# A change to a kernel

A Trainium2 kernel in Tile. Each change is traced through the code before it is run; then its result is given, and at the end why.

## The inputs

From the reference program:

~~~python
D_MODEL = 1024
BATCH = 1
SEQ = 1024
DEPTH = 2
CTX_LEN = 256
GRID_W = 64
D_MIX = D_MODEL
D_SSD = D_MIX // 2
SSD_HEAD_DIM = 64
SSD_HEADS = D_SSD // SSD_HEAD_DIM
SSD_GROUPS = 2
SSD_HPG = SSD_HEADS // SSD_GROUPS
SSD_STATE = 128
SSD_CONV = 3
SSD_CHUNK = 128
D_S5 = D_MIX - D_SSD
S5_CH = 16
S5_GROUPS = D_S5 // S5_CH
S5_STATE = 64
FFN_CONV = 3
D_FF = 2816
XBC_DIM = D_SSD + 2 * SSD_GROUPS * SSD_STATE
D_PROJ = D_SSD + XBC_DIM + 2 * SSD_HEADS + D_S5
NORM_EPS = 1e-6
kernel_name = 'hybrid_bidir_ssd_s5_flow_block'
~~~

The reference program's inputs, by name, type and shape:

~~~text
x: float32 [1, 1024, 1024]
c: float32 [1, 1024]
ctx: float32 [1, 256, 1024]
c_ctx: float32 [1024]
w_ada: float32 [2, 1024, 6144]
b_ada: float32 [2, 6144]
g_pre_mix: float32 [2, 1024]
g_post_mix: float32 [2, 1024]
g_pre_ffn: float32 [2, 1024]
g_post_ffn: float32 [2, 1024]
w_in: float32 [2, 1024, 2064]
ssd_conv_w: float32 [2, 3, 1024]
ssd_conv_b: float32 [2, 1024]
ssd_dt_bias: float32 [2, 2, 8]
ssd_a_log: float32 [2, 2, 8]
ssd_d: float32 [2, 8]
ssd_norm_g: float32 [2, 512]
s5_a_re: float32 [2, 2, 32, 64]
s5_a_im: float32 [2, 2, 32, 64]
s5_log_dt: float32 [2, 2, 32]
s5_b_re: float32 [2, 32, 64, 16]
s5_b_im: float32 [2, 32, 64, 16]
s5_c_re: float32 [2, 32, 16, 64]
s5_c_im: float32 [2, 32, 16, 64]
s5_d: float32 [2, 512]
s5_glu_w: float32 [2, 512, 512]
s5_glu_b: float32 [2, 512]
w_out: float32 [2, 1024, 1024]
ffn_w_up: float32 [2, 1024, 5632]
ffn_conv_w: float32 [2, 3, 5632]
ffn_conv_b: float32 [2, 5632]
ffn_w_down: float32 [2, 2816, 1024]
~~~

## The kernel

This version passes the check below. Parts that the changes do not touch are left out, as marked.

~~~python
import itertools
import math
from contextlib import ExitStack
import concourse.bass as bass
import concourse.tile as tile
from concourse import mybir
from concourse._compat import with_exitstack
F32 = mybir.dt.float32
F32R = mybir.dt.float32r
I32 = mybir.dt.int32
AF = mybir.ActivationFunctionType
OP = mybir.AluOpType
AX = mybir.AxisListType
P = 128
D = 1024
KT = D // P
SEQ = 1024
CTX = 256
TOK = SEQ + CTX
DEPTH = 2
# ... lines 21 to 27 left out
CA = TOK // 8 + GAP
# ... lines 29 to 34 left out
def dap(t, offset, dims):
    return bass.AP(tensor=t.tensor, offset=t.offset + offset, ap=[list(d) for d in dims])
class Queue:
    def __init__(self, kern, eng):
        self.kern, self.eng, self.last = kern, eng, None
    def __getattr__(self, name):
        f = getattr(self.eng, name)
        def call(*a, **k):
            i = f(*a, **k)
            if self.last is not None:
                self.kern.order(i, self.last)
            self.tail = i
            return i
        return call
class Ahead:
    def __init__(self, todo):
        self.todo, self.ready = list(todo), []
    def fetch(self):
        if self.todo:
            self.ready.append(self.todo.pop(0)())
    def __call__(self, fetch=True):
        if not self.ready:
            self.fetch()
        w = self.ready.pop(0)
# ... lines 59 to 64 stand in the diff
        self.dff = I["ffn_w_down"].shape[1]
        self.pe, self.sp = Queue(self, tc.nc.tensor), Queue(self, tc.nc.sync)
        self.bg, self.fg, self.late, self.flags, self.fgn, self.ytb = [], [], [], set(), 1, 2
        self.hold = None
        self.pause = False
    def pools(self):
        tc, ctx = self.tc, self.ctx
        self.const = ctx.enter_context(tc.tile_pool(name="const", bufs=1))
        self.par = ctx.enter_context(tc.tile_pool(name="par", bufs=2))
        self.tiny = ctx.enter_context(tc.tile_pool(name="tiny", bufs=1))
        self.wp = ctx.enter_context(tc.tile_pool(name="wp", bufs=2))
        self.act = ctx.enter_context(tc.tile_pool(name="act", bufs=1))
        self.units, self.unit_of = list(range(33)), {}
        self.psm = ctx.enter_context(tc.tile_pool(name="psm", bufs=4, space=bass.MemoryType.PSUM))
        self.pss = ctx.enter_context(tc.tile_pool(name="pss", bufs=4, space=bass.MemoryType.PSUM))
        self.dram = ctx.enter_context(tc.tile_pool(name="dram", bufs=1, space=bass.MemoryType.DRAM))
    def pool(self, name, bufs=1, **kw):
        return self.tc.tile_pool(name=name, bufs=bufs, reuse_waits="tile", **kw)
    def tick(self, n=1):
        for _ in range(n):
            late, self.late = self.late, []
            for k, f in late:
                if k:
                    self.late.append((k - 1, f))
                else:
                    f()
            for _ in range(self.fgn):
                while self.fg and next(self.fg[0], StopIteration) is StopIteration:
                    self.fg.pop(0)
            while self.bg and not self.pause:
                it = self.bg.pop(0)
                if next(it, StopIteration) is not StopIteration:
                    self.bg.append(it)
                    break
    def defer(self, k, f):
        self.late.append((k, f))
    def flush(self):
        while self.late:
            k, f = self.late.pop(0)
# ... lines 104 to 108 left out
    def flag(self, name, it):
        self.flags.add(name)
        def run():
            yield from it
# ... lines 113 to 115 left out
        return self.pss.tile([P, 512], F32, name=name, tag="ps")
# ... lines 117 to 133 left out
    def vexp(self, out, x, shape, pool=None):
# ... lines 135 to 150 left out
        s1, s2 = mk("ve_s1", I32), mk("ve_s2", I32)
# ... lines 152 to 154 left out
        v.tensor_scalar(s1, h, 127.0, 8388608.0, op0=OP.add, op1=OP.mult)
        v.tensor_scalar(s2, k, 127.0, 8388608.0, op0=OP.add, op1=OP.mult)
        v.scalar_tensor_tensor(q, q, 1.0, s1.bitcast(F32), op0=OP.add, op1=OP.mult)
        v.tensor_tensor(out, q, s2.bitcast(F32), op=OP.mult)
# ... lines 159 to 196 left out
    def s5_tables(self, l, pool, pa):
        nc, I = self.nc, self.I
        v = nc.vector
        lam = self.par.tile([P, 2, 3, 32], F32, name="lam", bufs=1)
        pw = pool.tile([P, 2, 9, 32], F32, name="pw")
# ... lines 202 to 204 left out
        if True:
            if True:
# ... lines 207 to 217 left out
                step = pa.tile([32, 2], F32, name="step")
# ... lines 219 to 262 left out
                fr = pa.tile([P, 2, 32], F32, name="fr")
# ... lines 264 to 284 left out
        T = dict(lam=lam, wt=self.dram.tile([P, GP, 2, 2, P], F32, name=f"wt{l}"),
# ... lines 286 to 293 left out
    def s5_tabw(self, l, T, par, pool, engs, G=2, nb=2, lag=0):
        nc = self.nc
        pw, nC, bb, dcol = par
        def put(w, e, d):
            for i in range(0, G, 2):
                ps = self.psum()
                for g in range(2):
                    for j in range(2):
                        self.pe.transpose(ps[:, (2 * g + j) * P:(2 * g + j + 1) * P],
                                          w[j][:, i + g].rearrange("p k c -> p (k c)"), self.ident)
                ws = pool.tile([P, 2, 2 * P], F32, name="ws", bufs=3 if lag else 1)
                nc.scalar.copy(ws.rearrange("p g n -> p (g n)"), ps)
                g0 = G * e + i
                self.defer(1, lambda ws=ws, g0=g0: self.sp.dma_start(
                    T["wt"][:, g0:g0 + 2, d].rearrange("p g j n -> p g (j n)"), ws))
# ... lines 309 to 319 left out
    def s5_tabc(self, l, T, par, pool, engs, G=2, nb=2, lag=0):
        nc, v = self.nc, self.nc.vector
        pw, nC, bb, dcol = par
# ... lines 323 to 336 left out
        def put(cc, bd, q, d, e):
            if e == 0:
                st["pk"] = self.psum()
            pk = st["pk"]
            k0 = 1 if d else 0
            for g in range(G):
                i = G * e + g
                for j in range(2):
                    self.pe.matmul(pk[32 * i:32 * i + 32, :P], bd[:, d, j, i].rearrange("p a c -> p (a c)"),
                                   cc[j][:, g, k0:k0 + 8].rearrange("p k c -> p (k c)"),
                                   start=j == 0, stop=j == 1, tile_position=(0, 32 * i))
            if e < 4 // G - 1:
                return
            pkv = pk[:, :P].rearrange("p (k c) -> p k c", c=CH)
            if d == 0:
                kks = st["kks"] = pool.tile([P, 15, CH], F32, name="kks")
                v.tensor_copy(kks[:, 7:15], pkv)
                v.scalar_tensor_tensor(kks[:, 7], self.eye16, dcol[:, q:q + 1], kks[:, 7], op0=OP.mult, op1=OP.add)
            else:
                kks = st["kks"]
                v.tensor_copy(kks[:, 0:7], pkv[:, 0:7])
                v.tensor_tensor(kks[:, 7], pkv[:, 7], kks[:, 7], op=OP.add)
                self.defer(1, lambda: self.sp.dma_start(dap(kk, q * P * 240, [[240, P], [1, 240]]),
                                                        kks.rearrange("p k c -> p (k c)")))
# ... lines 361 to 378 left out
        for _ in range(4 + 4 * lag):
# ... lines 380 to 383 left out
    def s5_inputs(self, T, X, ut, pool):
        nc = self.nc
        nxt = None
        for i in range(9):
            cur, nxt = nxt, []
            if i < 8:
# ... lines 390 to 392 left out
                for g in (2 * i, 2 * i + 1):
                    W = pool.tile([P, 2, 2, P], F32, name="tabW", bufs=3)
# ... lines 395 to 421 left out
        t = pool.tile([P, 2, 4, n], F32, name="sp")
# ... lines 423 to 455 left out
    def s5_save(self, X, xh, d):
        tail = self.sp.tail
# ... lines 458 to 462 left out
    def s5_out(self, T, ut, xh, yd, pool, c0=0):
# ... lines 464 to 466 left out
        for q in range(GP + 2):
            if q < GP:
# ... lines 469 to 475 left out
                H = self.unit(4 * CA).rearrange("p (h d c) -> p h d c", h=2, d=2)
# ... lines 477 to 483 left out
            if q % 4 == 0:
                Y = pool.tile([P, 8, CA], F32, name="Y8")
            r = 2 * (q % 2)
            ps = self.psm.tile([P, 512], F32, name="mm")
# ... lines 488 to 501 left out
    def params(self, l, q):
        nc, I, par = self.nc, self.I, self.par
        v = nc.vector
        pr = self.prs[l] = {}
# ... lines 506 to 515 left out
        ps = self.psum()
# ... lines 517 to 521 left out
        nt = 2 * self.dff // P
        n = 2 * nt
        fc = par.tile([P, 4 * nt], F32, name="fcols")
        fr = [par.tile([P, P], F32, name="frows", tag="rows", bufs=3) for _ in range(2)]
# ... lines 526 to 551 left out
        ps = self.psum()
# ... lines 553 to 557 left out
    def ada(self, l, pr, blocks, n1, ahead, gap=0):
# ... lines 559 to 562 left out
        nb = len(blocks)
        todo = [(i, k) for i in range(nb) for k in range(0, KT, n1)]
        raws, ps = {}, None
        for n in range(len(todo) + ahead):
            if n < len(todo):
                i, k = todo[n]
                if n1 == 1:
                    raw = self.unit(512).unsqueeze(1)
                else:
                    raw = self.wp.tile([P, n1, 512], F32, name="adaw", bufs=1)
# ... lines 573 to 575 left out
            if n >= ahead:
                i, k0 = todo[n - ahead]
                raw = raws.pop(n - ahead)
# ... lines 579 to 591 left out
        ps = self.psum()
# ... lines 593 to 598 left out
    def modvec(self, pr, which, k0=0, k1=KT):
# ... lines 600 to 614 left out
    def split(self, src, nk, n=P, eng=None):
        nc = self.nc
        raw = self.wp.tile([P, KT * P], F32, name="raw")
        hi = self.wp.tile([P, KT * P], F32R, name="whi")
        lo = self.wp.tile([P, KT * P], F32R, name="wlo")
        m = nk * n
        self.sp.last = nc.sync.dma_start(raw[:, :m].rearrange("p (k n) -> p k n", n=n), src)
# ... lines 622 to 625 left out
    def mm3(self, ps, w, a, sl, first=True, last=True):
        mm = self.nc.tensor.matmul
        whi, wlo = w
        for k, (ahi, alo) in enumerate(a):
            mm(ps, whi[:, k], ahi[:, sl], start=first and k == 0, stop=False)
            mm(ps, whi[:, k], alo[:, sl], start=False, stop=False)
            i = mm(ps, wlo[:, k], ahi[:, sl], start=False, stop=last and k == len(a) - 1)
        self.pe.last = i
    def unit(self, n, dt=F32):
        i = self.units.pop(0)
        u = self.act.tile([P, UN], F32, name="unit", tag=f"unit{i}")[:, :n]
        self.unit_of[u.tensor.name] = i
        return u if dt is F32 else u.bitcast(dt)
    def free(self, *ts):
        for t in ts:
            u = self.unit_of.pop(t.tensor.name, None)
            if u is not None:
                self.units.append(u)
    def stats(self, xs, n, pool, bufs=3):
        nc, v = self.nc, self.nc.vector
        tmp = lambda name: pool.tile([P, n], F32, name=name, tag="nt", bufs=bufs)
        acc = tmp("sq")
        nc.scalar.activation(acc, xs[0], AF.Square)
        for x in xs[1:]:
            sq = tmp("sqk")
            nc.scalar.activation(sq, x, AF.Square)
            v.tensor_tensor(acc, acc, sq, op=OP.add)
        nt = n // P
        yield
        ps = self.psum()
        for j in range(nt):
            self.pe.matmul(ps[:, j:j + 1], acc[:, j * P:(j + 1) * P], self.ones[:, 0:1], start=True, stop=True)
        rs = self.tiny.tile([P, 5], F32, name="rs")
        self.rstd(rs[:, :nt], ps[:, :nt], nt, len(xs) * P)
        R = acc
        yield
        for j0 in range(0, nt, 4):
            m = min(4, nt - j0)
# ... lines 664 to 667 left out
            nc.scalar.copy(R[:, j0 * P:(j0 + m) * P], ps[:, :m * P])
        return R
    def segs(self, t0, n):
        c = max(0, min(CTX - t0, n))
        return [(slice(a, b), r) for a, b, r in ((0, c, 1), (c, n, 0)) if a < b]
    def prenorm(self, xs, blk, R, A, B, out, pool, eng=None):
        for k in range(KT):
            out.append(self.split_act(self.normed(xs, k, blk, R, A, B, pool), blk[1], eng))
            yield
    def normed(self, xs, k, blk, R, A, B, pool):
        t0, n, _ = blk
        t = pool.tile([P, n], F32, name="pn_t", tag="nt")
        self.nc.vector.tensor_tensor(t, xs[k], R, op=OP.mult)
        for sl, r in self.segs(t0, n):
            self.nc.scalar.activation(t[:, sl], t[:, sl], AF.Identity, bias=B[:, k, r:r + 1], scale=A[:, k, r:r + 1])
        self.free(xs[k])
        return t
    def halves(self, src, n, out, pool):
        h = n // 2
        v, g = self.nc.vector, self.nc.gpsimd
        lo, hi = slice(0, h), slice(h, n)
        out += [[] for _ in range(7)]
        for k in range(KT // 2):
            b1, b2 = src(k), src(k + 4)
            t12, t34 = self.unit(n), self.unit(n)
            t1, t2, t3, t4 = t12[:, lo], t12[:, hi], t34[:, lo], t34[:, hi]
            g.tensor_tensor(t1, b1[:, hi], b1[:, lo], op=OP.subtract)
            v.tensor_tensor(t3, b2[:, hi], b1[:, hi], op=OP.subtract)
            g.tensor_tensor(t2, b2[:, hi], t1, op=OP.subtract)
            v.tensor_tensor(t4, b2[:, lo], t2, op=OP.subtract)
            for i, t in enumerate((b1[:, lo], t2, t3, t4, t1, b2[:, lo], b2[:, hi])):
                u = self.unit(n, F32R)
                self.nc.scalar.copy(u[:, lo], t)
                (g if i % 2 else v).tensor_tensor(u[:, hi], t, u[:, lo].bitcast(F32), op=OP.subtract)
# ... lines 702 to 735 stand in the diff
        def mul(i):
            ps = self.psm.tile([P, 512], F32, name="mm")[:, :n // 2]
            self.mm3(ps, w[i], b[i], slice(0, n // 2))
# ... lines 739 to 754 stand in the diff
    def postnorm(self, xs, blk, G, pool, save):
        nc, v = self.nc, self.nc.vector
        t0, n, _ = blk
        R = yield from self.stats(xs, n, pool, self.nb)
        for k in range(KT):
            xk = pool.tile([P, n], F32, name="xk", tag="nt")
            self.sp.dma_start(xk, self.xd[:, k, t0:t0 + n])
            v.tensor_tensor(xs[k], xs[k], R, op=OP.mult)
            for sl, r in self.segs(t0, n):
                v.scalar_tensor_tensor(xs[k][:, sl], xs[k][:, sl], G[:, k, r:r + 1], xk[:, sl], op0=OP.mult, op1=OP.add)
            if save:
                self.sp.dma_start(self.xd[:, k, t0:t0 + n], xs[k])
            yield
    def load_block(self, blk, pool, copy):
        t0, n, _ = blk
        xt = pool.tile([P, KT, HB], F32, name="xt", tag="big", bufs=2)
        T = []
        for j in range(n // P):
            tok = t0 + j * P
            for h in range(2):
                t = self.unit(512)
                src = dap(self.I["ctx"], tok * D + 512 * h, [[D, P], [1, 512]]) if tok < CTX else \
                    dap(self.I["x"], (tok - CTX) * D + 512 * h, [[D, P], [1, 512]])
                self.sp.dma_start(t, src)
                T.append(t)
        yield
        for i, t in enumerate(T):
# ... lines 782 to 785 left out
            self.free(t)
            copy(xt[:, 4 * h:4 * h + 4, j * P:(j + 1) * P], ps.rearrange("p (k t) -> p k t", k=4))
            if h:
                yield
        return [xt[:, k] for k in range(KT)]
    def save_block(self, xs, blk):
        t0, n, _ = blk
        for k in range(KT):
            self.sp.dma_start(self.xd[:, k, t0:t0 + n], xs[k])
    def store_out(self, xs, blk, pool):
        nc = self.nc
        t0, n, _ = blk
        for j in range(n // P):
            for h in range(2):
# ... lines 800 to 802 left out
                ob = pool.tile([P, 512], F32, name="ob", tag="nt")
                nc.scalar.copy(ob, ps)
                self.sp.dma_start(dap(self.out, (t0 - CTX + j * P) * D + h * 512, [[D, P], [1, 512]]), ob)
# ... lines 806 to 810 left out
            ps = self.psm.tile([P, 512], F32, name="mm")[:, :n]
# ... lines 812 to 814 left out
    def proj_first(self, ws, a):
        o = [[(t0, n, self.psm.tile([P, 512], F32, name="mm")[:, :n]) for t0, n in BLK0[0][2]] for _ in ws]
# ... lines 817 to 821 left out
        def it(pieces):
# ... lines 823 to 826 left out
    def proj_u(self, w, H, m, blocks, ut, pool):
# ... lines 828 to 835 left out
        def put():
            for g in range(8):
                self.sp.dma_start(dap(ut, (8 * m + g) * CA, [[NG * CA, CH], [CH * NG * CA, T8], [1, CA]]),
                                  ub[g * CH:(g + 1) * CH])
        self.defer(0, put)
    def split_dt(self, l):
        nc, g = self.nc, self.nc.gpsimd
        raw = self.wp.tile([P, KT, 16], F32, name="rawdt", tag="raw")
        self.sp.last = nc.sync.dma_start(raw, self.win(l, 1536, 16))
# ... lines 845 to 854 left out
        for _, t0, n, ps in self.proj(w, H, parts):
# ... lines 856 to 859 left out
        for _, t0, n, ps in self.proj(w, H, parts):
# ... lines 861 to 890 left out
    def proj_conv(self, W, H, i, parts, xbc, pr, halo, pool, pp, src=None):
# ... lines 892 to 918 left out
    def ssd_pre(self, dtT, pr, cumr, keep, pool, S):
        nc, v = self.nc, self.nc.vector
        W = NCH * 16
# ... lines 922 to 949 left out
        self.after = v.scalar_tensor_tensor(v3(dA), v3(dt), -1.0, pr["ea"][:, None, :].to_broadcast([P, NCH, 16]),
                               op0=OP.mult, op1=OP.mult)
        yield
        ps = self.psum()
# ... lines 954 to 961 left out
        ps = self.psum()
# ... lines 963 to 973 left out
        ps = self.psum()
        self.pe.transpose(ps[:, :P], cum[:, :P], self.ident)
        self.pe.transpose(ps[:W - P, P:2 * P], cum[:, P:], self.ident)
        cr = pool.tile([P, 2 * P], F32, name="cr")
# ... lines 978 to 990 left out
        ps = self.psum()
# ... lines 992 to 1042 left out
    def ssd_loads(self, c, dr, xbc, out, pool):
# ... lines 1044 to 1047 left out
        if out:
            C["R"] = []
            for d in range(2):
                R = pool.tile([P, 8, P], F32, name="R", bufs=5)
# ... lines 1052 to 1057 left out
    def ssd_first(self, C, hf, S, xbc, dr, pool):
# ... lines 1059 to 1074 left out
        for d, hp in ((0, C["hf"]), (1, C["hb"])):
            R = C["R"][d]
# ... lines 1077 to 1093 left out
    def ssd_second(self, C, pr, yp, pool):
# ... lines 1095 to 1102 left out
        Y = pool.tile([P, 4, P], F32, name="Y", tag="yt", bufs=self.ytb)
        nc.gpsimd.tensor_tensor(Y, C["xf"], pr["dcol"].unsqueeze(2).to_broadcast([P, 4, P]), op=OP.mult)
        v.tensor_tensor(Y, v4(yd), Y, op=OP.add)
        off = [(hp, ec) for hp, ec in zip((C["hf"], C["hb"]), C["ec"]) if hp is not None]
        for hp, ec in off:
# ... lines 1108 to 1112 left out
            v.tensor_tensor(yp if hp is off[-1][0] else Y, Y, ec, op=OP.add)
    def ssd_norm(self, yp, tok, xbc, Y, blks, pr, pool):
# ... lines 1115 to 1119 left out
        R = yield from self.stats([yp[:, k] for k in range(4)], 2 * P, pool, 2)
        for b, (t0, n, _) in enumerate(blks):
            a, e = max(tok, t0), min(tok + 2 * P, t0 + n)
            if a >= e:
                continue
            sl = slice(a - tok, e - tok)
            for k in range(4):
                if Y[b][k] is None:
                    Y[b][k] = self.unit(n)
                v.scalar_tensor_tensor(Y[b][k][:, a - t0:e - t0], yp[:, k, sl], pr["ssd_norm_g"][:, k:k + 1], R[:, sl],
                                       op0=OP.mult, op1=OP.mult)
    def gate_load(self, yd, k, t0, segs):
        g = self.unit(sum(n for _, n in segs))
        for o, n in segs:
            c0 = (t0 + o) // T8 + (GAP if t0 + o >= CTX else 0)
            self.sp.dma_start(g[:, o:o + n].rearrange("p (t c) -> p t c", t=T8),
                              yd[k * P:(k + 1) * P, :, c0:c0 + n // T8])
        return g
    def gate_gelu(self, g):
        self.nc.scalar.activation(g, g, AF.Gelu_apprx_tanh)
    def s5_gate(self, W, G, GS, segs, pieces, Y, pr):
        nc, v = self.nc, self.nc.vector
        for m in range(4):
            w = W()
            s = self.unit(sum(n for _, n in segs))
            for o, n in pieces:
                ps = self.psm.tile([P, 512], F32, name="mm")[:, :n]
                self.mm3(ps, w, GS, slice(o, o + n))
                nc.scalar.activation(s[:, o:o + n], ps, AF.Tanh, bias=pr["hglu_b"][:, m:m + 1], scale=0.5)
                v.scalar_tensor_tensor(s[:, o:o + n], s[:, o:o + n], 1.0, G[m][:, o:o + n], op0=OP.add, op1=OP.mult)
            Y[4 + m] = self.unit(sum(n for _, n in segs))
            for o, n in segs:
                nc.scalar.activation(Y[4 + m][:, o:o + n].rearrange("p (c t) -> p c t", t=T8),
                                     s[:, o:o + n].rearrange("p (t c) -> p c t", t=T8), AF.Copy, scale=0.5)
# ... lines 1154 to 1164 stand in the diff
            out = new()
            mt.append(out)
            for o, n in blk[2]:
                ps = self.psm.tile([P, 512], F32, name="mm")[:, :n]
                self.mm3(ps, w, a, slice(o, o + n))
# ... lines 1170 to 1176 stand in the diff
        F = 2 * self.dff
        f = pr["ffn"]
        gsz = -(-nt // ng)
        groups, j = [], 0
        for i in range(ng):
            e = j + (nt - j) // (ng - i)
            groups.append(list(range(j, e)))
            j = e
        def up_tile(j):
            half = []
            for s in range(2):
                ft = s * nt + j
                w = self.split(dap(self.I["ffn_w_up"], l * D * F + ft * P, [[F, P], [P * F, KT], [1, P]]), KT, eng=nc.gpsimd if s or l else None)
                c = pool.tile([P, n], F32, name="fc", bufs=self.fcb)
                for o, m in pieces:
                    row = CTX if t0 + o < CTX else 64
                    ps = self.psm.tile([P, 512], F32, name="mm")[:, :m]
                    self.mm3(ps, w, h2, slice(o, o + m))
                    cp = c[:, o:o + m]
                    nc.scalar.activation(cp, ps, AF.Identity, bias=f[3][:, ft:ft + 1], scale=f[1][:, ft:ft + 1])
                    cr = cp.rearrange("p (r w) -> p r w", w=row)
                    pv = ps.rearrange("p (r w) -> p r w", w=row)
                    v.scalar_tensor_tensor(cr[:, :, 1:], pv[:, :, :row - 1], f[0][:, ft:ft + 1], cr[:, :, 1:],
                                           op0=OP.mult, op1=OP.add)
                    v.scalar_tensor_tensor(cr[:, :, :row - 1], pv[:, :, 1:], f[2][:, ft:ft + 1], cr[:, :, :row - 1],
                                           op0=OP.mult, op1=OP.add)
                half.append(c)
                self.tick()
            nc.scalar.activation(half[0], half[0], AF.Silu)
            v.tensor_tensor(half[0], half[0], half[1], op=OP.mult)
            g = pool.tile([P, 2, n], F32R, name="g", bufs=gsz + 1)
# ... lines 1208 to 1239 stand in the diff
                if j not in G:
                    G[j] = up_tile(j)
# ... lines 1242 to 1252 stand in the diff
                    acc.append(new())
                self.tick()
                for o, c in pieces:
                    ps = self.psm.tile([P, 512], F32, name="mm")[:, :c]
                    self.mm3(ps, w, [G[j] for j in grp], slice(o, o + c))
                    if gi == 0:
# ... lines 1259 to 1264 stand in the diff
    def mods(self, l, cbs, which, par=False, gap=0):
        if par:
            yield from self.params(l, self.sp)
        yield from self.ada(l, self.prs[l], cbs, 2, 1, gap)
        for w in which:
            self.modvec(self.prs[l], w)
    def chain(self, l, blk, mt, out, pool, hd=None):
        pr = self.prs[l]
        A, B = pr["A2"], pr["ada"][:, 24:32]
        yield from self.postnorm(mt, blk, pr["G1"], pool, True)
        R = yield from self.stats(mt, blk[1], pool, self.nb)
        if hd is not None:
            for k in range(KT):
                self.sp.dma_start(hd[k], self.normed(mt, k, blk, R, A, B, pool))
                yield
        elif l == DEPTH - 1:
            yield from self.halves(lambda k: self.normed(mt, k, blk, R, A, B, pool), blk[1], out, pool)
        else:
            yield from self.prenorm(mt, blk, R, A, B, out, pool)
    def s5_setup(self, l, side, engs):
        pt = self.stack.enter_context(self.pool(f"tp{l}", side=side))
        with self.pool(f"s5a{l}", side=side) as pa:
            tp = yield from self.s5_tables(l, pt, pa)
        with self.pool(f"tab{l}", side=side) as pb:
            yield from self.s5_tabw(l, self.T[l], tp, pb, engs)
            for _ in range(4):
                yield
            yield from self.s5_tabc(l, self.T[l], tp, pb, engs)
    def open_keep(self, l):
        es = ExitStack()
        return es, es.enter_context(self.pool(f"keep{l}", side="right"))
    def layer(self, l, H):
        nc, dr = self.nc, self.dram
        pr = self.prs[l]
        last = l == DEPTH - 1
        g = nc.gpsimd
        blks = BLK1 if last else BLK0
# ... lines 1302 to 1308 left out
        pz = [(0, CTX, HB - CTX)] + p1 if last else p0 + p1
        halo = self.par.tile([P, 8, 2], F32, name="halo")
        lefts, es = ExitStack(), ExitStack()
        rights, keep = self.open_keep(l) if l else self.keep0
        S = {}
        tile_ = lambda c: lambda: self.split(self.win(l, c * P), KT, eng=g)
        W = Ahead([tile_(4 + i) for i in range(0 if l else 3, 4)] +
                  [lambda m=m: self.split(self.win(l, 1552 + m * P), KT, eng=g) for m in range(4)] +
# ... lines 1317 to 1320 left out
        with self.inp0 if l == 0 else ExitStack() as es0:
# ... lines 1322 to 1331 left out
            T = self.T[l]
# ... lines 1333 to 1357 left out
        X = px.tile([P, 2, 32, CA + 1], F32, name="X")
        with self.pool(f"inb{l}", side="right") as pool:
            conv = lambda i, p, pp=None: self.proj_conv(W, H, i, p, xbc, pr, halo, pool, pp)
            with self.pool(f"si{l}") as pu:
                it = self.s5_inputs(T, X, ut, pu)
# ... lines 1363 to 1380 left out
            post = lefts.enter_context(self.pool(f"sp{l}"))
# ... lines 1382 to 1413 left out
        Y, mt = [[None] * KT for _ in range(2)], []
# ... lines 1415 to 1419 left out
        def work():
# ... lines 1421 to 1430 left out
            G, GS = [[], []], [[], []]
# ... lines 1432 to 1450 left out
            for k in range(4):
                G[1].append(self.gate_load(yd, k, blks[1][0], segs[1]))
# ... lines 1453 to 1455 left out
            gate = self.s5_gate(W, G[0], GS[0], segs[0], blks[0][2], Y[0], pr)
            for k in range(4):
                self.gate_gelu(G[1][k])
            for k in range(4):
                next(gate)
                GS[1].append(self.split_act(G[1][k], tot))
                yield
            next(gate, None)
            yield from self.s5_gate(W, G[1], GS[1], segs[1], blks[1][2], Y[1], pr)
        bg = work()
        def fill(it, n):
            for _ in range(n):
                next(it, None)
        pl = pool
        pool = rights.enter_context(self.pool(f"ssd{l}", side="right"))
        self.ytb = 3
        hf, norms = None, []
        for t in range(NCH + 2):
            if t + 1 < NCH and t + 1 not in C:
                C[t + 1] = self.ssd_loads(t + 1, ds, xbc, t + 1 >= first, pl)
            if t < NCH:
                cur = self.ssd_first(C[t], hf, S, xbc, ds, pool)
                hf = next(cur)
            old = list(norms)
            for i in old:
                next(i, None)
            c = t - 1
            if first <= c < NCH:
                if c % 2 == 0:
                    yp = pool.tile([P, 4, 2 * P], F32, name="yp", bufs=2)
                self.ssd_second(C[c], pr, yp[:, :, (c % 2) * P:(c % 2 + 1) * P], pool)
                if c % 2:
                    norms.append(self.ssd_norm(yp, (c - 1) * P, xbc, Y, blks, pr, pool))
                    next(norms[-1])
            fill(cur, 1)
            if t == 8:
                bg = itertools.chain(bg, self.wout(W, blks[0], Y[0], lambda: self.unit(blks[0][1]), mt))
            n = (4,4,5,5,5,5,5,3,2,2,2,2)[t]
            fill(bg, n // 2)
            for i in old:
                next(i, None)
            fill(bg, n - n // 2)
            if t > 6:
                self.tick(1)
        for i in norms:
            fill(i, 5)
        fill(bg, 100)
# ... lines 1503 to 1524 stand in the diff
        if not last:
            self.bg += [self.flag("A1", self.mods(1, range(4), ("A1",), True)),
                        self.s5_setup(1, "right", itertools.repeat(g))]
        self.fcb = 3
        def load(k):
            t = pn.tile([P, blks[1][1]], F32, name="hk", tag="nt")
            self.sp.dma_start(t, hd[k])
            return t
        H = [[], []]
        def finish(b, acc):
            blk = blks[b]
            yield from self.postnorm(acc, blk, pr["G2"], pn, not last)
            if last:
                yield from self.store_out(acc, blk, pn)
            else:
# ... lines 1540 to 1547 stand in the diff
                if b == 0:
                    self.bg.append(self.mods(1, range(4, 12), ("G1", "A2", "G2")))
            self.fg.append(finish(b, acc))
        while self.bg or last and self.fg:
            self.tick()
        self.flush()
        fs.close()
        return H
    def run(self):
        nc, tc = self.nc, self.tc
        self.pools()
        self.consts()
        self.xd = self.dram.tile([P, KT, TOK], F32, name="xd")
        self.prs = [None] * 2
        self.T = [None] * 2
        H = [[], []]
        v, g = nc.vector, nc.gpsimd
        self.keep0 = self.open_keep(0)
        self.tabs = ExitStack()
        pt = self.tabs.enter_context(self.pool("tp0", side="right"))
        def run(it):
            try:
                while True:
                    next(it)
            except StopIteration as e:
                return e.value
        self.inp0 = ExitStack()
        self.pin = self.inp0.enter_context(self.pool("in0", side="right"))
        with self.pool("r0", side="right") as pool, self.pool("nr0", 3, side="right") as p2, self.pool("s5a0") as pa:
# ... lines 1577 to 1579 left out
            next(par)
            ld = self.load_block(BLK0[0], pool, nc.scalar.copy)
            next(ld)
            ada = [self.ada(0, pr[0], range(h, 4, 2), 1, 16) for h in range(2)]
            ws = []
            for i in range(2):
                for _ in range(8):
                    next(ada[0])
                ws.append(self.split(self.win(0, (4 + i) * P), KT, eng=g))
            xt = run(ld)
            for _ in range(16):
                next(ada[1])
            st = self.stats(xt, HB, p2)
            for _ in range(11):
                next(ada[0])
            next(st)
            next(st)
            tb = self.s5_tables(0, pt, pa)
            next(tb)
            ld1 = self.load_block(BLK0[1], pool, v.tensor_copy)
            next(ld1)
# ... lines 1601 to 1603 left out
            R = run(st)
            run(ada[0])
            self.modvec(pr[0], "A1", 0, 4)
            pn = self.prenorm(xt, BLK0[0], R, pr[0]["A1"], pr[0]["ada"], H[0], p2, g)
# ... lines 1608 to 1626 left out
            R = run(st)
# ... lines 1628 to 1641 left out
        for l in range(DEPTH):
            H = self.layer(l, H)
# ... lines 1644 to 1652 left out
def kernel(**inputs):
# ... lines 1654 to 1665 left out
    for i, (shape, dtype) in enumerate(_OUTS):
        dt = _mybir.dt.from_np(_np.dtype(dtype))
        outs.append(nc.dram_tensor(f"out_{i}_dram", shape, dt, kind="ExternalOutput").ap())
# ... lines 1669 to 1672 left out
~~~

## The check

Each version is built for the chip and then run in the instruction-level simulator with its race detector on. The run must end, and the outputs must be finite and agree with the reference within bounds. A version can fail by a data race, a semaphore race, a deadlock, NaN or inf, wrong values, a read of memory that it has not written, or a refusal by the build. The simulator fills memory that was never written with NaN and refuses most reads of bytes that still belong to an earlier tile. Tile gives a tile its slot at its first write; tiles of one tag take their slots in the order in which the code first writes them, while other ready work may be reordered; a deadlock over slots is found when the kernel is built. The race detector takes semaphore waits and drains, with what follows from them, as order. Queue order serves between TensorE's matmuls and transposes, except in the row-tile case below; on another engine it does not order a compute instruction's write after an earlier compute instruction's read, whatever the distance. It also counts as data races, when nothing orders them, two engines on one PSUM bank and 32-partition quadrant, reads included; two matmuls from different row tiles of one tiling mode into one bank and quadrant; and two Pool instructions in which different Q7 cores both read or both write the same 16 partitions, the cores being counted from each operand's start partition. A wait on an engine's compute instruction covers its earlier compute instructions. Most reads of SBUF or PSUM bytes last written under another tensor's name are refused, padding included.

## Change 1, to the kernel above

~~~diff
--- before.py
+++ after.py
@@ -59,6 +59,42 @@
         if fetch:
             self.fetch()
         return w
+class Steps:
+    def __init__(self, todo):
+        self.todo, self.out, self.gen = list(todo), None, None
+    def begin(self):
+        self.out, self.gen = [], iter(())
+        if self.todo:
+            self.gen = self.todo.pop(0)(self.out)
+            next(self.gen)
+    def step(self):
+        next(self.gen, None)
+    def take(self):
+        if self.out is None:
+            self.begin()
+        for _ in self.gen:
+            pass
+        out = self.out
+        self.begin()
+        return out
+class Steps:
+    def __init__(self, todo):
+        self.todo, self.out, self.gen = list(todo), None, None
+    def begin(self):
+        self.out, self.gen = [], iter(())
+        if self.todo:
+            self.gen = self.todo.pop(0)(self.out)
+            next(self.gen)
+    def step(self):
+        next(self.gen, None)
+    def take(self):
+        if self.out is None:
+            self.begin()
+        for _ in self.gen:
+            pass
+        out = self.out
+        self.begin()
+        return out
 class Kern:
     def __init__(self, ctx, tc, I, out):
         self.ctx, self.tc, self.nc, self.I, self.out = ctx, tc, tc.nc, I, out
@@ -702,34 +738,51 @@
                 out[i].append((u[:, lo], u[:, hi]))
             self.free(t12, t34)
             yield
-    def left(self, src, pool):
+    def slot(self, pool, down=False):
+        tag = "whi"
+        if not down:
+            i, self.ring = self.ring, (self.ring + 1) % 7
+            if i < 5:
+                return pool.tile([P, 2, 4 * P], F32R, name="ws", bufs=5)
+            tag = "wlo"
+        return self.wp.tile([P, 2, 4 * P], F32R, name="wd", tag=tag)
+    def slot_split(self, x, pool, eng, down=False):
+        m = x.shape[-1]
+        w = self.slot(pool, down)
+        self.nc.scalar.copy(w[:, 0, :m], x)
+        eng.tensor_tensor(w[:, 1, :m], x, w[:, 0, :m].bitcast(F32), op=OP.subtract)
+        f = lambda t: t.rearrange("p (k n) -> p k n", n=P)
+        return f(w[:, 0, :m]), f(w[:, 1, :m])
+    def left(self, src, out, pool):
         nc, v, g = self.nc, self.nc.vector, self.nc.gpsimd
         m = 4 * P
-        raw = [self.wp.tile([P, KT * P], F32, name="raw"), pool.tile([P, KT * P], F32, name="raw2", bufs=1)]
-        for s in range(2):
-            self.sp.last = nc.sync.dma_start(raw[s].rearrange("p (k n) -> p k n", n=P), src(s))
-        a11, a12, a21, a22 = [raw[s][:, j * m:(j + 1) * m] for s in range(2) for j in range(2)]
+        raw = {}
+        for i in (2, 3, 0, 1):
+            raw[i] = pool.tile([P, m], F32, name="rw", bufs=6)
+            self.sp.last = nc.sync.dma_start(raw[i].rearrange("p (k n) -> p k n", n=P),
+                                             src(i // 2)[:, i % 2 * 4:i % 2 * 4 + 4])
+        a11, a12, a21, a22 = [raw[i] for i in range(4)]
         s1, s2, s3, s4 = [self.unit(m) for _ in range(4)]
-        f = lambda t: t.rearrange("p (k n) -> p k n", n=P)
-        def put(x, eng):
-            w = pool.tile([P, 2, m], F32R, name="sw", bufs=5)
-            nc.scalar.copy(w[:, 0], x)
-            eng.tensor_tensor(w[:, 1], x, w[:, 0].bitcast(F32), op=OP.subtract)
-            return f(w[:, 0]), f(w[:, 1])
+        put = lambda x, eng: out.append(self.slot_split(x, pool, eng))
+        yield
         g.tensor_tensor(s1, a21, a22, op=OP.add)
+        put(a11, v)
+        yield
         g.tensor_tensor(s2, s1, a11, op=OP.subtract)
-        hi, lo = self.wp.tile([P, KT * P], F32R, name="whi"), self.wp.tile([P, KT * P], F32R, name="wlo")
-        nc.scalar.copy(hi, raw[0])
-        v.tensor_tensor(lo[:, :m], a11, hi[:, :m].bitcast(F32), op=OP.subtract)
-        w = [(f(hi[:, :m]), f(lo[:, :m])), put(s2, v)]
+        put(s2, v)
+        yield
         g.tensor_tensor(s3, a11, a21, op=OP.subtract)
-        w += [put(s3, v), put(a22, g), put(s1, v)]
-        g.tensor_tensor(lo[:, m:], a12, hi[:, m:].bitcast(F32), op=OP.subtract)
-        w.append((f(hi[:, m:]), f(lo[:, m:])))
+        put(s3, v)
+        yield
+        put(a22, g)
+        yield
+        put(s1, v)
+        yield
         g.tensor_tensor(s4, a12, s2, op=OP.subtract)
-        w.append(put(s4, g))
+        put(a12, g)
+        yield
+        put(s4, g)
         self.free(s1, s2, s3, s4)
-        return w
     def seven(self, w, b, n, ra, rb):
         v = self.nc.vector
         lo, hi = slice(0, n // 2), slice(n // 2, n)
@@ -739,16 +792,23 @@
             return ps
         add = lambda o, ps, x: v.tensor_tensor(o, ps, x, op=OP.add)
         self.nc.scalar.copy(ra[:, lo], mul(0))
+        yield
         add(ra[:, hi], mul(1), ra[:, lo])
+        yield
         add(rb[:, hi], mul(2), ra[:, hi])
+        yield
         add(rb[:, lo], mul(3), rb[:, hi])
+        yield
         ps = mul(4)
         add(rb[:, hi], ps, rb[:, hi])
         add(ra[:, hi], ps, ra[:, hi])
+        yield
         add(ra[:, lo], mul(5), ra[:, lo])
+        yield
         add(ra[:, hi], mul(6), ra[:, hi])
-    def split_act(self, t, n, eng=None, pool=None):
-        hi, lo = [pool.tile([P, n], F32R, name="sa", bufs=2 * KT) if pool else self.unit(n, F32R) for _ in range(2)]
+        yield
+    def split_act(self, t, n, eng=None, new=None):
+        hi, lo = new or (self.unit(n, F32R), self.unit(n, F32R))
         self.nc.scalar.copy(hi, t)
         (eng or self.nc.vector).tensor_tensor(lo, t, hi.bitcast(F32), op=OP.subtract)
         return hi, lo
@@ -1154,11 +1214,11 @@
             self.free(s, G[m])
             yield
         self.free(*itertools.chain(*GS))
-    def wout(self, W, blk, y, new, mt, pool=None):
+    def wout(self, W, blk, y, new, mt, place=None):
         nc = self.nc
         a = []
         for k in range(KT):
-            a.append(self.split_act(y[k], blk[1], pool=pool))
+            a.append(self.split_act(y[k], blk[1], new=place and place(k)))
             self.free(y[k])
         for m in range(KT):
             w = W()
@@ -1170,7 +1230,7 @@
                 nc.scalar.copy(out[:, o:o + n], ps)
             yield
         self.free(*itertools.chain(*a))
-    def ffn(self, l, blk, h2, new, pr, pool, ng, tail=iter(())):
+    def ffn(self, l, blk, h2, new, pr, pool, ng):
         nc, v = self.nc, self.nc.vector
         t0, n, pieces = blk
         nt = self.dff // P
@@ -1208,32 +1268,6 @@
             nc.scalar.copy(g[:, 0], half[0])
             v.tensor_tensor(g[:, 1], half[0], g[:, 0].bitcast(F32), op=OP.subtract)
             return g[:, 0], g[:, 1]
-        def up_pair(j):
-            F0 = l * D * F + j * P
-            w = self.left(lambda s: dap(self.I["ffn_w_up"], F0 + s * nt * P, [[F, P], [P * F, KT], [1, P]]), pool)
-            r = [pool.tile([P, n], F32, name=f"fr{s}", bufs=1) for s in range(2)]
-            self.seven(w, h2, n, *r)
-            self.tick()
-            half = []
-            for s in range(2):
-                ft = s * nt + j
-                c = pool.tile([P, n], F32, name="fc", bufs=self.fcb)
-                nc.scalar.activation(c, r[s], AF.Identity, bias=f[3][:, ft:ft + 1], scale=f[1][:, ft:ft + 1])
-                cr, rr = c.rearrange("p (r w) -> p r w", w=64), r[s].rearrange("p (r w) -> p r w", w=64)
-                v.scalar_tensor_tensor(cr[:, :, 1:], rr[:, :, :63], f[0][:, ft:ft + 1], cr[:, :, 1:],
-                                       op0=OP.mult, op1=OP.add)
-                v.scalar_tensor_tensor(cr[:, :, :63], rr[:, :, 1:], f[2][:, ft:ft + 1], cr[:, :, :63],
-                                       op0=OP.mult, op1=OP.add)
-                half.append(c)
-            self.tick()
-            nc.scalar.activation(half[0], half[0], AF.Silu)
-            v.tensor_tensor(half[0], half[0], half[1], op=OP.mult)
-            g = pool.tile([P, 2, n], F32R, name="g", bufs=gsz + 1)
-            nc.scalar.copy(g[:, 0], half[0])
-            v.tensor_tensor(g[:, 1], half[0], g[:, 0].bitcast(F32), op=OP.subtract)
-            return g[:, 0], g[:, 1]
-        if len(h2) == 7:
-            up_tile = up_pair
         G, acc = {}, []
         for gi, grp in enumerate(groups):
             for j in grp:
@@ -1242,11 +1276,7 @@
             if gi + 1 < ng:
                 j = groups[gi + 1][0]
                 G[j] = up_tile(j)
-            if gi + 1 == ng:
-                self.free(*itertools.chain(*itertools.chain(*h2) if len(h2) == 7 else h2))
             for m in range(KT):
-                if gi + 1 == ng:
-                    next(tail, None)
                 w = self.split(dap(self.I["ffn_w_down"], (l * self.dff + grp[0] * P) * D + m * P,
                                    [[D, P], [P * D, len(grp)], [1, P]]), len(grp), eng=nc.gpsimd)
                 if gi == 0:
@@ -1259,6 +1289,82 @@
                         nc.scalar.copy(acc[m][:, o:o + c], ps)
                     else:
                         v.tensor_tensor(acc[m][:, o:o + c], ps, acc[m][:, o:o + c], op=OP.add)
+        self.free(*itertools.chain(*h2))
+        return acc
+    def ffn_halves(self, l, blk, B, W, new, pr, pool, ng, tail):
+        nc, v = self.nc, self.nc.vector
+        t0, n, _ = blk
+        nt = self.dff // P
+        f = pr["ffn"]
+        gsz = -(-nt // ng)
+        cuts = [nt * i // ng for i in range(ng + 1)]
+        groups = [list(range(*c)) for c in zip(cuts, cuts[1:])]
+        post = iter(())
+        def gate(j, r, out):
+            half = []
+            for s in range(2):
+                ft = s * nt + j
+                c = pool.tile([P, n], F32, name="fc", bufs=2)
+                nc.scalar.activation(c, r[s], AF.Identity, bias=f[3][:, ft:ft + 1], scale=f[1][:, ft:ft + 1])
+                half.append(c)
+            yield
+            for s in range(2):
+                ft = s * nt + j
+                cr, rr = half[s].rearrange("p (r w) -> p r w", w=64), r[s].rearrange("p (r w) -> p r w", w=64)
+                v.scalar_tensor_tensor(cr[:, :, 1:], rr[:, :, :63], f[0][:, ft:ft + 1], cr[:, :, 1:],
+                                       op0=OP.mult, op1=OP.add)
+                v.scalar_tensor_tensor(cr[:, :, :63], rr[:, :, 1:], f[2][:, ft:ft + 1], cr[:, :, :63],
+                                       op0=OP.mult, op1=OP.add)
+                if s == 0:
+                    nc.scalar.activation(half[0], half[0], AF.Silu)
+                yield
+            v.tensor_tensor(half[0], half[0], half[1], op=OP.mult)
+            yield
+            g = pool.tile([P, 2, n], F32R, name="g", bufs=gsz + 1)
+            nc.scalar.copy(g[:, 0], half[0])
+            yield
+            v.tensor_tensor(g[:, 1], half[0], g[:, 0].bitcast(F32), op=OP.subtract)
+            out += [g[:, 0], g[:, 1]]
+        def up(j):
+            nonlocal post
+            w = W.take()
+            r = [pool.tile([P, n], F32, name=f"fr{s}", bufs=2) for s in range(2)]
+            for i, _ in enumerate(self.seven(w, B, n, *r)):
+                W.step()
+                next(post, None)
+                if i in (2, 5):
+                    self.tick()
+            for _ in post:
+                pass
+            G[j] = []
+            post = gate(j, r, G[j])
+        G, acc = {}, []
+        for gi, grp in enumerate(groups):
+            for j in grp + groups[gi + 1][:1] if gi + 1 < ng else grp:
+                if j not in G:
+                    up(j)
+            if gi + 1 == ng:
+                self.free(*itertools.chain(*itertools.chain(*B)))
+                for _ in post:
+                    pass
+            for m in range(KT):
+                if gi + 1 == ng:
+                    next(tail, None)
+                raw = self.wp.tile([P, KT * P], F32, name="raw")[:, :len(grp) * P]
+                self.sp.last = nc.sync.dma_start(raw.rearrange("p (k n) -> p k n", n=P),
+                                                 dap(self.I["ffn_w_down"], (l * self.dff + grp[0] * P) * D + m * P,
+                                                     [[D, P], [P * D, len(grp)], [1, P]]))
+                w = self.slot_split(raw, pool, v if m < 3 else nc.gpsimd, True)
+                next(post, None)
+                if gi == 0:
+                    acc.append(new())
+                self.tick()
+                ps = self.psm.tile([P, 512], F32, name="mm")[:, :n]
+                self.mm3(ps, w, [G[j] for j in grp], slice(0, n))
+                if gi == 0:
+                    nc.scalar.copy(acc[m], ps)
+                else:
+                    v.tensor_tensor(acc[m], ps, acc[m], op=OP.add)
         for _ in tail:
             pass
         return acc
@@ -1503,22 +1609,38 @@
         rights.close()
         while self.bg:
             self.tick()
-        self.nb = 4 if last else 3
+        self.nb = 3
         pn = es.enter_context(self.pool(f"n{l}", self.nb))
         pm = es.enter_context(self.pool(f"m{l}", 8))
         new = lambda: pm.tile([P, blks[0][1]], F32, name="acc")
         mt1, H2 = [], [[], []]
-        with self.pool(f"wa{l}") if last else ExitStack() as pw:
-            it = self.wout(W, blks[1], Y[1], new, mt1, pw if last else None)
-            ch = self.chain(l, blks[0], mt, H2[0], pn)
-            for _ in range(7):
-                fill(it, 1)
-                fill(ch, 3)
-            for i in (it, ch):
-                fill(i, 100)
+        fs, place = ExitStack(), None
+        if last:
+            pg = fs.enter_context(self.pool(f"f{l}", 2))
+            self.ring = 0
+            nt, F = self.dff // P, 2 * self.dff
+            up = lambda j: lambda out: self.left(lambda s: dap(self.I["ffn_w_up"], l * D * F + (s * nt + j) * P,
+                                                               [[F, P], [P * F, KT], [1, P]]), out, pg)
+            LW = Steps([up(j) for j in range(nt)] * 2)
+            def place(k):
+                n = blks[1][1]
+                if k < 4:
+                    g = pg.tile([P, 2, n], F32R, name="g", bufs=4)
+                    return g[:, 0], g[:, 1]
+                if k < 6:
+                    return [pg.tile([P, n], F32R, name="fa", tag=f"fr{s}", bufs=2) for s in range(2)]
+                if k < 7:
+                    return [pg.tile([P, n], F32R, name="fa", tag="fc", bufs=2) for s in range(2)]
+        it, ch = self.wout(W, blks[1], Y[1], new, mt1, place), self.chain(l, blks[0], mt, H2[0], pn)
+        for _ in range(7):
+            fill(it, 1)
+            fill(ch, 3)
+        for i in (it, ch):
+            fill(i, 100)
         self.before = es
-        self.stack = fs = ExitStack()
-        pg = fs.enter_context(self.pool(f"f{l}", 2))
+        self.stack = fs
+        if not last:
+            pg = fs.enter_context(self.pool(f"f{l}", 2))
         self.fgn = 2
         hd = [self.dram.tile([P, blks[1][1]], F32, name=f"h{k}") for k in range(KT)] if last else None
         self.fg = [self.chain(l, blks[1], mt1, H2[1], pn, hd)]
@@ -1540,8 +1662,10 @@
                 R = yield from self.stats(acc, blk[1], pn)
                 yield from self.prenorm(acc, blk, R, self.prs[1]["A1"], self.prs[1]["ada"], H[b], pn)
         for b, blk in enumerate(blks):
-            tail = self.halves(load, blk[1], H2[1], pn) if last and b == 0 else iter(())
-            acc = self.ffn(l, blk, H2[b], new, pr, pg, 5, tail)
+            if last:
+                acc = self.ffn_halves(l, blk, H2[b], LW, new, pr, pg, 8, iter(()) if b else self.halves(load, blk[1], H2[1], pn))
+            else:
+                acc = self.ffn(l, blk, H2[b], new, pr, pg, 5)
             if not last:
                 while "A1" in self.flags:
                     self.tick()
~~~

### Trace

1. Inventory, in diff order.
- `Steps` is added twice with the same text; the second definition replaces the first.
- `slot`/`slot_split` add a 7-long ring: five `ws` tiles (pool f1), then two `wd` tiles on `wp` tag `wlo`. Down weights go on tag `whi`.
- `left` becomes a generator with four `rw` tiles [128,512] (bufs 6) and four units.
- `seven` becomes a generator with seven yields. `split_act`/`wout` take `new`/`place`.
- `ffn` loses its halves path and its tail, and frees `h2` at the end.
- `ffn_halves` is new: 8 groups, `g` bufs 4, `fr0`/`fr1` bufs 2, `fc` bufs 2.
- `layer` sets `nb` to 3, opens f1 before `wout`, drops `wa1`, and defines `LW` and `place`.

2. Does product i get the right weight? Puts run a11, s2, s3, a22, s1, a12, s4, the same order as the removed list. `src(i // 2)[:, i % 2 * 4:...]` gives i=0,1 from s=0 and i=2,3 from s=1, so a11, a12, a21, a22 are unchanged. Every operand of s1 to s4 is read after its write: s4 reads s2, which is freed only at the end.

3. Can the ring deadlock? The first `take` drains left(0), making seven puts on ws 0-4 and wlo 0-1, then begins left(1). In up(0) the loop body runs after `mul(i)`, and step i then makes put i of left(1). That put needs the slot `mul(i)` has just read. Seven puts per `left` keep the ring aligned. A middle trip, j=10, repeats this. On the last trip of block 1 `todo` is empty and `gen` is `iter(())`. The down weights use `whi` only, so the two `wlo` tiles held across the down loop block nobody.

4. `rw`: left(j+1) loads four tiles into six slots. Two of them wait for slots of left(j)'s tiles, whose readers are all emitted by then because `take` drains the generator. `self.sp.last` makes other sync DMAs follow these loads, and the loads wait only on earlier code.

5. Do the units run out? There are 33. In `wout` for block 1, `place(7)` returns None, so two units are used; `mt` holds 8. Halves at k=0: 10-2+2+7=17, then 15 after `free(t12, t34)`. The next peaks are 22, 27 and 32 at k=3. That fits in 33.
During `ffn_halves`: 28 for B plus 4 for `left` is 32. At the tail, has the next `left` still got its four? `begin` takes one yield, six more yields follow, and the seventh `step` reaches `self.free(s1, s2, s3, s4)`. So up(21) ends with them returned; the tail needs 30 of 33.

6. Is `gate` finished before its output is read? `cuts` are 0,2,5,8,11,13,16,19,22. Group 0 runs up(0), up(1), up(2). gate(1) is finished by the seven `next(post, None)` calls in up(2). gate(2) needs six `next` calls and gets eight in the m loop, before group 1 reads G[2]. In group 7, up(20) and up(21) run, then the explicit drain. `out += [...]` fills the very list stored in `G[j]`, so the matmuls see it.

7. Slots of `g`: group 1 holds 2,3,4 plus lookahead 5, four in all. The slots of 0 and 1 are released by group 0's matmuls, earlier in code. `gsz` is 3, so `gsz + 1` equals the 4 in `place`. `place` also takes two each of fr0 and fr1, and two `fc`: k=0-3, 4-5 and 6 fit exactly. They are released by wout's matmuls, emitted before any FFN tile. Every reuse is written whole before being read; `gate` writes all of `c` first and `seven` fills both halves of `r`.

8. `fr` with two buffers: gate(j) reads r(j) while `seven` fills r(j+1). gate(j) is drained before up(j+2) allocates. `fc` pairs never overlap, since gate(j) ends before gate(j+1) starts.

9. `acc` has 8 buffers, held first by `mt1`. Block 0 runs six ticks, 12 chain steps, before its m loop. The normed step for k is number 13+k, and m=0 ticks to step 14 before its copy. Step 14+2m is past 13+m, so the reader always precedes.
For block 1, `finish(0)` has done postnorm at step 10. The yields of `store_out` are left out. If it yields per half, its final reads are steps 17 and 18, in the m=2 tick, after the acc[0] and acc[1] copies in code. Does that lock? The transposes must follow only mm3 of m=1 or m=2, `psm` has four slots, and at most three products are waiting. The two whi slots turn over on matmuls and the two raw slots on the reads of `slot_split`, not on the copies into `acc`. Blocked copies let other ready work pass, so the cycle does not close.

10. `nb=3`: halves holds R, b1 and b2, three `nt` tiles. The tail's `hk` tiles need two, and chain 1 finished long before. Postnorm needs R and xk. It is tight, but nothing needs a fourth at once.

11. Space, KiB per partition. The old f1 was raw2 4, sw 20, fr 4, fc 6, g 24, in all 58, beside `nt` 8: 66. The new f1 is ws 20, rw 12, g 16, fr 8, fc 4, in all 60, beside `nt` 6: 66. The pools open are the same ones, since nothing but `wa1` closed between the two opening points. `wd` is 4 KiB, the size of `whi`.

12. Operands: the Pool instructions touch SBUF only, all from partition 0. Products are 256 wide and the down product is 512 wide, one bank (the Trainium skill's PSUM page gives 512 fp32 per bank). Bank conflicts between PE, ACT and DVE stay on tracked tiles. Partial `w[:, 0, :m]` writes of 256 or 384 columns are read back only to `m`.

13. Layer 0: freeing `h2` later holds 16 units through the last down loop. H2[0]+H2[1] is 32, and the printed background there uses `wp` for ada raws. H[0]'s 16 are taken after ffn(0) returns, so 33 suffices.

14. Weighing: no fault is established. The riskiest new access is the ring slot rewritten by put i of the next tile, closed by `W.step()` running after `mul(i)`. The remaining doubt is a slot deadlock around `acc` in block 1 through lines left out. A pass is expected.

Verdict before the run: it passes the check (chance of passing: 79 in 100).

### Result

The version passed the check.

## Why change 1 passed

A near version deadlocked:

~~~text
DeadlockException: Deadlock detected!
Tile ws_24547 (needed by I-24548, InstTensorCopy from kernel.py::754) is waiting for a slot of tag 'wlo' of pool 'wp' (bufs=2); all of that tag's slots are held by ws_24344, ws_24387.
Tile raw_24636 (needed by I-24637, InstDMACopy from kernel.py::1354) is waiting for a slot of tag 'raw' (without tag= or offset=, a tile's tag is its name) of pool 'wp' (bufs=2); all of that tag's slots are held by raw_24545, raw_24619.
[cut]
~~~

From that version to this one (the hunks that bear on the fault; 4 others are left out):

~~~diff
--- before.py
+++ after.py
@@ -739,17 +739,15 @@
             self.free(t12, t34)
             yield
-    def slot(self, pool):
-        i, self.ring = self.ring, (self.ring + 1) % 9
-        if i < 4:
-            return self.wp.tile([P, 2, 4 * P], F32R, name="ws", tag=("whi", "wlo")[i % 2])
-        return pool.tile([P, 2, 4 * P], F32R, name="ws", bufs=5)
-    def raw(self, pool):
-        i, self.raws = self.raws, (self.raws + 1) % 4
-        if i < 2:
-            return self.wp.tile([P, KT * P], F32, name="raw")
-        return pool.tile([P, KT * P], F32, name="rw", bufs=2)
-    def slot_split(self, x, pool, eng):
+    def slot(self, pool, down=False):
+        tag = "whi"
+        if not down:
+            i, self.ring = self.ring, (self.ring + 1) % 7
+            if i < 5:
+                return pool.tile([P, 2, 4 * P], F32R, name="ws", bufs=5)
+            tag = "wlo"
+        return self.wp.tile([P, 2, 4 * P], F32R, name="wd", tag=tag)
+    def slot_split(self, x, pool, eng, down=False):
         m = x.shape[-1]
-        w = self.slot(pool)
+        w = self.slot(pool, down)
         self.nc.scalar.copy(w[:, 0, :m], x)
         eng.tensor_tensor(w[:, 1, :m], x, w[:, 0, :m].bitcast(F32), op=OP.subtract)
@@ -1351,9 +1351,9 @@
                 if gi + 1 == ng:
                     next(tail, None)
-                raw = self.raw(pool)[:, :len(grp) * P]
+                raw = self.wp.tile([P, KT * P], F32, name="raw")[:, :len(grp) * P]
                 self.sp.last = nc.sync.dma_start(raw.rearrange("p (k n) -> p k n", n=P),
                                                  dap(self.I["ffn_w_down"], (l * self.dff + grp[0] * P) * D + m * P,
                                                      [[D, P], [P * D, len(grp)], [1, P]]))
-                w = self.slot_split(raw, pool, nc.gpsimd)
+                w = self.slot_split(raw, pool, v if m < 3 else nc.gpsimd, True)
                 next(post, None)
                 if gi == 0:
@@ -1633,9 +1649,4 @@
                         self.s5_setup(1, "right", itertools.repeat(g))]
         self.fcb = 3
-        nt, F = self.dff // P, 2 * self.dff
-        self.ring = self.raws = 0
-        up = lambda j: lambda out: self.left(lambda s: dap(self.I["ffn_w_up"], l * D * F + (s * nt + j) * P,
-                                                           [[F, P], [P * F, KT], [1, P]]), out, pg)
-        LW = Steps([up(j) for j in range(nt)] * 2)
         def load(k):
             t = pn.tile([P, blks[1][1]], F32, name="hk", tag="nt")
@@ -1653,5 +1664,5 @@
         for b, blk in enumerate(blks):
             if last:
-                acc = self.ffn_halves(l, blk, H2[b], LW, new, pr, pg, 6, iter(()) if b else self.halves(load, blk[1], H2[1], pn))
+                acc = self.ffn_halves(l, blk, H2[b], LW, new, pr, pg, 8, iter(()) if b else self.halves(load, blk[1], H2[1], pn))
             else:
                 acc = self.ffn(l, blk, H2[b], new, pr, pg, 5)
~~~

The easiest place to break is the weight ring across a down loop. Each `up(j)` runs `W.step()` seven times, so all seven weights of the next `left` are already held when the down loop starts. They are read only in the next `up`, after eight down products. The passing `slot` gives up weights a ring of exactly seven, five `ws` and two on `wlo`. `slot_split(raw, pool, ..., True)` puts down weights on `whi`, outside the ring. Put i of the next tile takes the slot that `mul(i)` has just read.

The near version sent both kinds through one ring of nine. With `ng` 6, group 0 runs four ups, which makes 35 puts. The last seven sit at positions 1 to 7, and positions 8 and 0 are free. The third down weight lands on position 1, tag `wlo`, whose two slots (positions 1 and 3) hold next-up weights. That fits "waiting for a slot of tag 'wlo' ... held by ws_24344, ws_24387"; `ws_24547` is likely that down weight, and `raw_24636` likely a later down load queued behind it.

The rule comes from the message and the code: a tile waits until a slot of its tag is released, and here the release stands later in code than the wait, behind products whose `mm` tiles are first written after that of the waiting down product. Tile found it while building, so no program existed.

On a chip. No chip run of this version is shown, and a pass in the simulator leaves that open.

The trace in hindsight. The forecast was right. Step 3 decided it: seven puts per `left` against a ring of seven, with the down weights on `whi` only. Step 14 named the same slot reuse as the riskiest access. Recounting the unit peaks (17, 22, 27, 32, then 30 in the tail), the cuts, gate's six calls and the 66 KiB sums gives the same values. 

Step 9 rested on left-out lines for the yields of `store_out`, and its first count needs `stats` to have no yield in its left-out part. The pass settles that neither `acc` nor the three `nt` buffers deadlock in the build; it does not show which yield pattern holds. Step 13 covered only printed background work.

To carry over. When weights are prefetched one tile ahead through a slot ring, count the tiles still held when another loop begins, and check that this loop draws from a tag with slots that are released before those held tiles are read.
